# A change to a kernel

A Trainium2 kernel in Tile for eight cores. Each change is traced through the code before it is run; then its result is given, and at the end why.

## The inputs

From the reference program:

~~~python
D_MODEL = 1024
BATCH = 1
SEQ = 1024
DEPTH = 1
MEM_LEN = 256
N_MLSTM_HEADS = 4
MLSTM_HEAD_DIM = 128
MLSTM_WIDTH = N_MLSTM_HEADS * MLSTM_HEAD_DIM
CONV_WIDTH = 4
MLSTM_CHUNK = 128
N_DIFF_HEADS = 4
DIFF_QK_DIM = 64
DIFF_V_DIM = 2 * DIFF_QK_DIM
DIFF_WIDTH = N_DIFF_HEADS * DIFF_V_DIM
Q_BLOCK = 128
N_MEM_HEADS = 4
MEM_HEAD_DIM = 128
MEM_WIDTH = N_MEM_HEADS * MEM_HEAD_DIM
MIX_WIDTH = MLSTM_WIDTH + DIFF_WIDTH + MEM_WIDTH
IN_WIDTHS = (MLSTM_WIDTH, MLSTM_WIDTH, MLSTM_WIDTH,
             2 * N_DIFF_HEADS * DIFF_QK_DIM, 2 * N_DIFF_HEADS * DIFF_QK_DIM, DIFF_WIDTH, DIFF_WIDTH,
             MEM_WIDTH, MEM_WIDTH)
IN_WIDTH = 4608
NORM_EPS = 1e-6
kernel_name = 'hybrid_mlstm_diffattn_memxattn'
_first_inputs = setup_float32
_narrow_inputs = setup_float32
~~~

The reference program's inputs, by name, type and shape, before any split over the cores:

~~~text
x: bfloat16 [1, 1024, 1024]
mem: bfloat16 [1, 256, 1024]
norm_g: bfloat16 [1, 1024]
w_in: bfloat16 [1, 1024, 4608]
conv_w: bfloat16 [1, 4, 512]
conv_b: bfloat16 [1, 512]
wq_m: bfloat16 [1, 4, 128, 128]
wk_m: bfloat16 [1, 4, 128, 128]
wv_m: bfloat16 [1, 4, 128, 128]
w_if: bfloat16 [1, 1536, 8]
b_if: bfloat16 [1, 8]
mnorm_g: bfloat16 [1, 512]
skip_m: bfloat16 [1, 512]
lam_q1: bfloat16 [1, 64]
lam_k1: bfloat16 [1, 64]
lam_q2: bfloat16 [1, 64]
lam_k2: bfloat16 [1, 64]
dnorm_g: bfloat16 [1, 512]
mem_norm_g: bfloat16 [1, 1024]
w_mem_kv: bfloat16 [1, 1024, 1024]
w_out: bfloat16 [1, 1536, 1024]
final_g: bfloat16 [1024]
~~~

## The kernel

This version passes the check below. Parts that the changes do not touch are left out, as marked.

~~~python
from collections import deque
from concourse import mybir, bass
from concourse.libnrt import PhysicalAddress, get_dma_mask_from_physical, logical_to_physical_core_id
from concourse.masks import make_identity
BF = mybir.dt.bfloat16
F32 = mybir.dt.float32
ALU = mybir.AluOpType
ACTF = mybir.ActivationFunctionType
AX = mybir.AxisListType
ENG = mybir.EngineType
GROUPS = [list(range(8))]
NEG = -1.0e30
EPS = 1e-6
HF = (slice(0, 512), slice(512, 1024))
def input_shard_spec():
    return {"x": (None, ("core_a", "core_b", "hbm"), None)}
def bc(ap, shape):
    return ap.to_broadcast(shape)
class Ctx:
    pass
class Banks:
    def __init__(self, nc, ps, wsb, hT):
        self.nc, self.ps, self.wsb, self.hT, self.q = nc, ps, wsb, hT, deque()
    def bank(self, name, shape=(128, 512), dt=F32):
        return self.ps.tile(list(shape), dt, name=name, tag="b", bufs=6)
    def add(self, cost, fn):
        self.q.append((cost, fn))
    def fill(self, t):
        while self.q and t > 0:
            cost, fn = self.q.popleft()
            fn()
            t -= cost
    def projB(self, i, evac, name):
        for hf in range(2):
            box = []
            def step(k, hf=hf, box=box):
                if k == 0:
                    box.append(self.bank("%s%d" % (name, hf)))
                self.nc.tensor.matmul(box[0][:], self.wsb[:, i, k], self.hT[:, k, HF[hf]], start=(k == 0), stop=(k == 7))
            for k in range(8):
                self.add(0.263, lambda k=k, step=step: step(k))
            self.add(0, lambda hf=hf, box=box: evac(hf, box[0]))
    def projA(self, i, evac, name):
        for g in range(2):
            box = []
            def step(c, k, g=g, box=box):
                if not box:
                    box.append(self.bank("%s%d" % (name, g), (128, 4, 128)))
                t0 = (4 * g + c) * 128
                self.nc.tensor.matmul(box[0][:, c], self.hT[:, k, t0:t0 + 128], self.wsb[:, i, k],
                                      start=(k == 0), stop=(k == 7))
            for c in range(4):
                for k in range(8):
                    self.add(0.066, lambda c=c, k=k, step=step: step(c, k))
            self.add(0, lambda g=g, box=box: evac(g, box[0]))
    def silu2(self, i, th, z, name):
        def evac(h, p):
            self.nc.scalar.activation(out=th[:, HF[h]], in_=p[:], func=ACTF.Tanh, scale=0.5)
            self.nc.vector.scalar_tensor_tensor(out=z[:, HF[h]], in0=th[:, HF[h]], scalar=1.0, in1=p[:],
                                                op0=ALU.add, op1=ALU.mult)
        self.projB(i, evac, name)
def kernel(tc, ins, outs):
# ... lines 63 to 65 left out
    SYNC_DEP = mybir.DependencyInfo(mybir.DependencyClass.Sync, mybir.DependencyReason.DATA)
    def rows(ap, k):
        return ap.rearrange("(k p) c -> p k c", p=128)
    g = Ctx()
    with tc.sbuf_pool(name="pool", bufs=1) as pool, tc.psum_pool(name="ps", bufs=1) as ps:
        def sb(shape, dt, name):
            return pool.tile(shape, dt, name=name)
        xs = sb([128, 1024], BF, "xs")
# ... lines 74 to 83 left out
        hcol = head * 128
        wsb = sb([128, 5, 8, 128], BF, "wsb")
        w_in = ins["w_in"][0]
        def load_w(i):
            if i == 3:
                off = hcol + (1 - role) * 512 + 3072
            elif i == 4:
                off = hcol + 4096
            else:
                off = hcol + role * 1536 + 512 * i
            return nc.sync.dma_start(out=wsb[:, i], in_=rows(w_in[:, bass.ds(off, 128)], 8))
        load_w(0)
        load_w(1)
# ... lines 97 to 101 left out
        ident = sb([128, 128], BF, "ident")
        make_identity(nc, ident[:])
        identf = sb([128, 128], F32, "identf")
        nc.gpsimd.tensor_copy(identf[:], ident[:])
        nc.gpsimd.dma_start(out=prm[0:4, :], in_=ins["conv_w"][0][:, bass.ds(hcol, 128)])
        for r, n in ((4, "mnorm_g"), (5, "skip_m"), (6, "dnorm_g"), (7, "conv_b")):
            nc.gpsimd.dma_start(out=prm[r:r + 1, :], in_=ins[n][:, bass.ds(hcol, 128)])
        maskT = sb([128, 128], BF, "maskT")
        nc.vector.memset(maskT[:], 0.0)
        nc.gpsimd.affine_select(out=maskT[:], in_=maskT[:], compare_op=ALU.is_ge, fill=NEG, base=0,
                                pattern=[[1, 128]], channel_multiplier=-1)
        junk = sb([128, 1024], F32, "junk")
# ... lines 114 to 116 left out
        mine = sb([128, 8, 128], BF, "mine")
        hT = sb([128, 8, 1024], BF, "hT")
        hT4 = hT[:].rearrange("p k (r t) -> p k r t", t=128)
        prmT = sb([128, 8], F32, "prmT_sb")
        mss = sb([128, 6], F32, "mss")
# ... lines 122 to 126 left out
        brow = sb([8, 512], BF, "brow")
        mgh = sb([128, 2], F32, "mgh")
        p0 = sb([128, 1028], BF, "p0")
        Q = [sb([128, 1024], BF, "Q%d" % m) for m in range(2)]
        K = [sb([128, 1024], BF, "K%d" % m) for m in range(2)]
        nmz = sb([128, 8, 128], BF, "nmz")
        recv = sb([128, 8, 16], F32, "recv")
        ycall = sb([128, 8, 128], BF, "ycall")
        half = (slice(0, 64), slice(64, 128))
        w_out_sb = sb([128, 12, 1024], BF, "w_out_sb")
        fgb = sb([128, 1024], BF, "fgb")
        yT = sb([128, 8, 128], BF, "yT")
        yall = sb([128, 8, 128], BF, "yall")
        yc = sb([128, 4, 128], BF, "yc")
        yo = sb([128, 1024], BF, "yo")
        yy = sb([128, 8, 1024], BF, "yy")
        with tc.collective(replica_groups=GROUPS, shared_outs=[hT[:], recv[:], ycall[:], yall[:], yy[:]], sems=15) as cc:
            g.cc = cc
            B = Banks(nc, ps, wsb, hT)
            with tc.manual_schedule(engines={ENG.PE, ENG.Activation, ENG.DVE}):
                nc.scalar.activation(out=junk[:, 0:512], in_=xs[:, 0:512], func=ACTF.Square, accum_out=ssa[:, 0:1])
                nc.vector.scalar_tensor_tensor(out=junk[:, 512:], in0=xs[:, 512:], scalar=1.0, in1=xs[:, 512:],
                                               op0=ALU.mult, op1=ALU.mult, accum_out=ssa[:, 1:2])
                nc.vector.tensor_scalar(ssa[:, 1:2], ssa[:, 1:2], 1.0 / 1024, EPS, ALU.mult, ALU.add)
                nc.scalar.activation(out=ssa[:, 2:3], in_=ssa[:, 0:1], func=ACTF.Sqrt, scale=1.0 / 1024, bias=ssa[:, 1:2])
                nc.vector.reciprocal(ssa[:, 3:4], ssa[:, 2:3])
                wps = B.bank("wps")
                def warm_pe(n, wps=wps):
                    for _ in range(n):
                        nc.tensor.matmul(wps[:], ident[:], xs[:, 0:512], start=True, stop=True)
                for hf in range(2):
                    nc.vector.tensor_scalar(xn[:, HF[hf]], xs[:, HF[hf]], ssa[:, 3:4], None, ALU.mult)
                warm_pe(3)
                pg_ps = B.bank("pg_ps", (128, 16), BF)
                nc.tensor.transpose(pg_ps[:], prg[:], ident[0:16, 0:16])
                nc.scalar.copy(gT_[:], pg_ps[:])
                xT = []
                for c in range(4):
                    p = B.bank("xT%d" % c, (128, 2, 128), BF)
                    for k in range(2):
                        nc.tensor.transpose(p[:, k], xn[:, (2 * c + k) * 128:(2 * c + k + 1) * 128], ident[:])
                    xT.append(p)
                warm_pe(5)
                for a in range(2):
                    nc.scalar.activation(out=junk[:], in_=mem[:, a], func=ACTF.Square, accum_out=mss[:, a:a + 1])
                if True:
                    for c in range(4):
                        sl = slice(2 * c, 2 * c + 2)
                        nc.vector.tensor_tensor(out=mine[:, sl], in0=xT[c][:],
                                                in1=bc(gT_[:, sl].unsqueeze(2), [128, 2, 128]), op=ALU.mult)
                        inc = cc.remote_dma_broadcast_einops(hT4[:, sl], mine[:, sl], remote_sem=cc.sems[c],
                                                             repeat="R p k f -> S p k R f")
                    trig0 = cc.triggers[0]
                    nc.vector.tensor_scalar(mss[:, 0:2], mss[:, 0:2], 1.0 / 1024, EPS, ALU.mult, ALU.add)
                    nc.scalar.activation(out=mss[:, 2:4], in_=mss[:, 0:2], func=ACTF.Sqrt)
                    nc.scalar.activation(out=warm[:, 0:1], in_=warm[:, 1:2], func=ACTF.Tanh)
                    nc.vector.reciprocal(mss[:, 4:6], mss[:, 2:4])
                    for a in range(2):
                        nc.vector.tensor_scalar(mn[a][:], mem[:, a], mss[:, 4 + a:5 + a], None, ALU.mult)
                    nc.vector.memset(wg[:], 0.0)
                    nc.vector.memset(p0[:, 0:4], 0.0)
                    nc.vector.tensor_scalar(brow[:], bc(identf[0:8, 7:8], [8, 512]), 0.5, None, ALU.mult)
                    for a in range(2):
                        mp = B.bank("mp%d" % a, (128, 8, 128), BF)
                        for k in range(8):
                            nc.tensor.transpose(mp[:, k], mn[a][:, k * 128:(k + 1) * 128], ident[:])
                        nc.vector.tensor_tensor(out=memT[:, :, a * 128:(a + 1) * 128], in0=mp[:],
                                                in1=bc(gT_[:, 8:16].unsqueeze(2), [128, 8, 128]), op=ALU.mult)
                    pt_ps = B.bank("prmT", (128, 8), BF)
                    nc.tensor.transpose(pt_ps[:], prm[:], ident[0:8, 0:8])
                    nc.scalar.copy(prmT[:], pt_ps[:])
                    warm_pe(2)
                    for j in range(4):
                        nc.vector.tensor_scalar(diagw[:, j], ident[:], prmT[:, j:j + 1], 0.5, ALU.mult, ALU.mult)
                    nc.vector.tensor_scalar(mgh[:], prmT[:, 4:6], 0.5, None, ALU.mult)
                    for m in range(2):
                        o = half[1 - m]
                        nc.gpsimd.memset(Q[m][o, :], 0.0)
                        nc.gpsimd.memset(K[m][o, :], 0.0)
                        nc.gpsimd.memset(K[m][o.start:o.start + 1, :], 1.0)
                    nc.gpsimd.memset(nmz[:], 0.0)
                    for c in range(4):
                        cc.wait_inc(cc.sems[c], inc, acquire=[hT4[:, 2 * c:2 * c + 2]])
                    xp = [ps.tile([128, 512], F32, name="p0_ps%d" % hf, tag="po", bufs=2) for hf in range(2)]
                    for k, hf in [(k, hf) for k in range(6) for hf in range(2)] + [(6, 0), (7, 0), (6, 1), (7, 1)]:
                        nc.tensor.matmul(xp[hf][:], wsb[:, 0, k], hT[:, k, HF[hf]], start=(k == 0), stop=(k == 7))
                    nc.scalar.copy(p0[:, 4:516], xp[0][:])
                    nc.vector.tensor_copy(p0[:, 516:772], xp[1][:, 0:256])
                    nc.scalar.copy(p0[:, 772:1028], xp[1][:, 256:512])
            def after_bcast(dma):
                tc.add_manual_dep(dma.ins, trig0.ins.name, SYNC_DEP, reason="queue behind gather")
                return dma
            def load_tail(trig):
                ds = [nc.sync.dma_start(out=w_out_sb[:, 4 * i:4 * i + 4], in_=rows(ins["w_out"][0][i * 512:(i + 1) * 512, :], 4))
                      for i in (2, 0, 1)]
                ds.append(nc.sync.dma_start(out=fgb[:], in_=ins["final_g"][:].unsqueeze(0).to_broadcast([128, 1024])))
                for d in ds:
                    tc.add_manual_dep(d.ins, trig.ins.name, SYNC_DEP, reason="queue order")
            for n, v in list(locals().items()):
                setattr(g, n, v)
            def send_y(r):
                cc.remote_dma_broadcast_einops(yall[:], yT[:], remote_sem=cc.sems[r + 4], rearrange="R f S t -> S f R t")
            def mul_yc():
                cc.wait_inc(cc.sems[5], 16, acquire=[ycall[:]])
                nc.gpsimd.tensor_tensor(out=yc[:], in0=ycall[:, 0:4], in1=ycall[:, 4:8], op=ALU.mult)
            def wait_y():
                cc.wait_inc(cc.sems[6], 8, acquire=[yall[:, 4:8]])
                cc.wait_inc(cc.sems[7], 8, acquire=[yall[:, 0:4]])
            g.send_y, g.wait_y, g.mul_yc = send_y, wait_y, mul_yc
            with tc.If(pid < 4) as cmp:
                with tc.sbuf_pool(name="mpool", bufs=1) as ap:
                    mlstm_arm(tc, nc, ins, g, ap)
            with cmp.Else():
                cc.wait_inc(cc.sems[4], 8, acquire=[recv[:]])
                with tc.sbuf_pool(name="dpool", bufs=1) as ap:
                    diff_arm(tc, nc, ins, g, ap)
            with tc.manual_schedule(engines={ENG.PE, ENG.Activation, ENG.DVE}):
                po = [ps.tile([128, 512], F32, name="po%d" % hf, tag="po", bufs=2) for hf in range(2)]
                for hf in range(2):
                    nc.tensor.matmul(po[hf][:], ident[:], xs[:, HF[hf]], start=True, stop=False)
                for r in range(4):
                    for hf in range(2):
                        nc.tensor.matmul(po[hf][:], yc[:, r], w_out_sb[:, 8 + r, HF[hf]], start=False, stop=False)
                for r in range(4, 8):
                    for hf in range(2):
                        nc.tensor.matmul(po[hf][:], yall[:, r], w_out_sb[:, r, HF[hf]], start=False, stop=False)
                for hf in range(2):
                    for r in range(4):
                        nc.tensor.matmul(po[hf][:], yall[:, r], w_out_sb[:, r, HF[hf]], start=False, stop=(r == 3))
                ss2 = sb([128, 6], F32, "ss2")
                pf = sb([128, 1024], F32, "pf")
                nc.scalar.activation(out=junk[:, HF[0]], in_=po[0][:], func=ACTF.Square, accum_out=ss2[:, 0:1])
                nc.vector.tensor_tensor(out=pf[:, HF[0]], in0=po[0][:], in1=fgb[:, HF[0]], op=ALU.mult)
                nc.vector.tensor_scalar(ss2[:, 2:3], ss2[:, 0:1], 1.0 / 1024, EPS, ALU.mult, ALU.add)
                nc.scalar.activation(out=junk[:, HF[1]], in_=po[1][:], func=ACTF.Square, accum_out=ss2[:, 1:2])
                nc.scalar.activation(out=ss2[:, 3:4], in_=ss2[:, 1:2], func=ACTF.Sqrt, scale=1.0 / 1024, bias=ss2[:, 2:3])
                nc.vector.tensor_tensor(out=pf[:, HF[1]], in0=po[1][:], in1=fgb[:, HF[1]], op=ALU.mult)
                nc.vector.reciprocal(ss2[:, 4:5], ss2[:, 3:4])
                nc.scalar.activation(out=yo[:, HF[0]], in_=pf[:, HF[0]], func=ACTF.Copy, scale=ss2[:, 4:5])
                nc.vector.tensor_scalar(yo[:, HF[1]], pf[:, HF[1]], ss2[:, 4:5], None, ALU.mult)
            if True:
                for arm in tc.SwitchCoreId([ENG.Pool], n=128):
                    rank = arm.logical % 8
                    phys = lambda r: logical_to_physical_core_id(arm.logical - rank + r, arm.node_id_4, trn_type="TRN2")
                    d = phys(0)
                    pa = PhysicalAddress.from_phys(d)
                    if rank != 0:
                        cc.remote_dma(yy[:, rank], yo[:], remote_sem=cc.sems[7 + rank], pid=pa.pnc, routing_id=pa.rid,
                                      dma_engine_mask=get_dma_mask_from_physical(arm.pa.phys, d))
                    else:
                        cc.wait_entry_barrier(synchronizes=[yy[:]])
                        for r in range(1, 8):
                            n = bin(get_dma_mask_from_physical(phys(r), d)).count("1")
                            cc.wait_inc(cc.sems[7 + r], n, acquire=[yy[:, r]])
        with tc.If(pid == 0):
            nc.scalar.dma_start(out=out[0, 0:128, :], in_=yo[:])
            for r in (4, 5, 6, 7, 1, 2, 3):
                eng = nc.sync if r % 2 else nc.scalar
                eng.dma_start(out=out[0, r * 128:(r + 1) * 128, :], in_=yy[:, r])
def mlstm_arm(tc, nc, ins, g, pool):
    cc = g.cc
    sb = lambda shape, dt, name: pool.tile(shape, dt, name=name)
    ident, identf, maskT, wm, wg, memT, mgh = g.ident, g.identf, g.maskT, g.wm, g.wg, g.memT, g.mgh
    recv, yT, ycall, hT, xm = g.recv, g.yT, g.ycall, g.hT, g.p0
    SC = 128.0 ** -0.5
    B = g.B
    bank, add, fill, mm = B.bank, B.add, B.fill, nc.tensor.matmul
    bsel = sb([128, 8], BF, "bsel")
    nc.sync.dma_start(out=bsel[:], in_=ins["b_if"][:, :].to_broadcast([128, 8]))
# ... lines 296 to 303 left out
    ones_bf = sb([128, 128], BF, "ones_bf")
    nc.gpsimd.memset(ones_bf[:], 1.0)
    onesf = sb([128, 128], F32, "onesf")
    nc.gpsimd.memset(onesf[:], 1.0)
# ... lines 308 to 322 left out
    thc = sb([128, 1024], BF, "thc")
    gsb = sb([128, 8, 16], F32, "gsb")
    kn = sb([128, 8, 128], BF, "kn")
    va = sb([128, 8, 129], BF, "va")
    nc.gpsimd.memset(va[:, :, 128:129], 1.0)
    qT = sb([128, 1024], BF, "qT")
    kT = sb([128, 1024], BF, "kT")
    scb = sb([128, 8, 128], BF, "scb")
    tho = sb([128, 8, 128], BF, "tho")
    thz = sb([128, 1024], BF, "thz")
# ... lines 333 to 340 left out
    pT = sb([128, 2, 1024], BF, "pT")
# ... lines 342 to 344 left out
    warm2 = sb([128, 1], F32, "warm2")
    def q_rows(lhs, rhs, evac, name):
        for h in range(2):
            def go(h=h):
                p = bank("%s%d" % (name, h), (128, 4, 128))
                for c in range(4):
                    mm(p[:, c], lhs(4 * h + c), rhs(4 * h + c), start=True, stop=True)
                evac(h, p)
            add(0.27, go)
    def q_cols(w, src, evac, name):
        for hf in range(2):
            def go(hf=hf):
                p = bank("%s%d" % (name, hf))
                mm(p[:], w, src[:, HF[hf]], start=True, stop=True)
                evac(hf, p)
            add(0.263, go)
    def act_copy(dst, scale=1.0):
        return lambda h, p: nc.scalar.activation(out=dst(h), in_=p[:], func=ACTF.Copy, scale=scale)
    def dve_copy(dst, scale=1.0):
        return lambda h, p: nc.vector.tensor_scalar(dst(h), p[:], scale, None, ALU.mult)
    with tc.manual_schedule(engines={ENG.PE, ENG.Activation, ENG.DVE, ENG.Pool}):
        cv = []
        for hf in range(2):
# ... lines 368 to 376 left out
        for hf in range(2):
# ... lines 378 to 402 left out
        def km_go():
            p = bank("km_ps", (128, 256))
            for k in range(8):
                mm(p[:], wkv[:, 0, k], memT[:, k], start=(k == 0), stop=(k == 7))
            nc.scalar.copy(kmT[:], p[:])
        def vm_go(a):
            p = bank("vm_ps%d" % a, (128, 128))
            for k in range(8):
                mm(p[:], memT[:, k, a * 128:(a + 1) * 128], wkv[:, 1, k], start=(k == 0), stop=(k == 7))
            nc.scalar.copy(vm[:, a, 0:128], p[:])
        def ms_go(i):
            p = bank("ms_ps%d" % i, (128, 2, 256))
            for c in range(2):
                t0 = (i * 2 + c) * 128
                mm(p[:, c], qcT[:, t0:t0 + 128], kmT[:], start=True, stop=True)
            nc.vector.tensor_reduce(out=mxn[:, i * 2:i * 2 + 2], in_=p[:], axis=AX.X, op=ALU.max, negate=True)
            for c in range(2):
                nc.gpsimd.tensor_scalar(dgm[:, 2 * i + c], ident[:], mxn[:, 2 * i + c:2 * i + c + 1], 1.0, ALU.mult, ALU.mult)
        def zm_ev(h, p):
            nc.scalar.activation(out=thz[:, HF[h]], in_=p[:], func=ACTF.Tanh, scale=0.5)
            nc.vector.scalar_tensor_tensor(out=zm[:, HF[h]], in0=thz[:, HF[h]], scalar=1.0, in1=p[:], op0=ALU.add, op1=ALU.mult)
# ... lines 424 to 430 left out
        fill(100)
        cc.wait_inc(cc.sems[4], 8, acquire=[recv[:]])
        gw = sb([128, 10, 8], F32, "gw")
        fa, fe, fl_, lf, P_, F_, u = (gw[:, i] for i in range(7))
        gts = sb([128, 16], F32, "gts")
        R_ = sb([128, 9], F32, "R_")
# ... lines 437 to 451 left out
        def kT_ev(h):
            nc.vector.tensor_scalar(kT[:, HF[h]], kTp[h][:], SC, None, ALU.mult)
# ... lines 454 to 492 left out
        E = sb([128, 4, 8], F32, "E")
# ... lines 494 to 496 left out
        D = sb([128, 8, 128], BF, "D")
        W = sb([128, 8, 128], BF, "W")
# ... lines 499 to 524 left out
        def kv(lo, hi):
            for c in range(lo, hi):
                mm(kvp[c // 3][:, c % 3], kn[:, c], vw[:, c], start=True, stop=True)
        def cf(c):
            k = kvp[c // 3][:, c % 3]
            if c == 0:
                nc.vector.tensor_copy(Cf[:, 0], k)
            else:
                nc.vector.scalar_tensor_tensor(out=Cf[:, c], in0=Cf[:, c - 1], scalar=dec[:, c:c + 1], in1=k,
                                               op0=ALU.mult, op1=ALU.add)
            nc.gpsimd.tensor_copy(Cb[:, c], Cf[:, c])
        def w_go(h):
            nc.vector.tensor_tensor(out=W[:, 4 * h:4 * h + 4], in0=scp[h][:], in1=D[:, 4 * h:4 * h + 4], op=ALU.mult)
        def mst_go(a, hf):
            st = bank("mst%d_%d" % (a, hf))
            mm(st[:], kmT[:, a * 128:(a + 1) * 128], qcT[:, HF[hf]], start=True, stop=False)
            mm(st[:], ones_bf[:], dgm[:].rearrange("p c t -> p (c t)")[:, HF[hf]], start=False, stop=True)
            nc.scalar.activation(out=pT[:, a, HF[hf]], in_=st[:], func=ACTF.Exp)
        def av_go(c0):
            cs = range(c0, min(c0 + 3, 8))
            n = len(cs)
            p = bank("oc%d" % c0, (128, 3, 129))
            for c in cs:
                for a in range(2):
                    mm(p[:, c - c0], pT[:, a, c * 128:(c + 1) * 128], vm[:, a], start=(a == 0), stop=(a == 1))
            nc.vector.reciprocal(rdc[:, c0:c0 + n], p[:, 0:n, 128])
            for c in cs:
                nc.scalar.activation(out=ocn[:, c], in_=p[:, c - c0, 0:128], func=ACTF.Copy, scale=rdc[:, c:c + 1])
        def oct_go():
            p = bank("ocT", (128, 8, 128), BF)
            for c in range(8):
                nc.tensor.transpose(p[:, c], ocn[:, c], ident[:])
            nc.scalar.activation(out=ycT[:], in_=p[:], func=ACTF.Copy, scale=0.5)
            cc.remote_dma_broadcast_einops(ycall[:], ycT[:], remote_sem=cc.sems[5], rearrange="R f S t -> S f R t")
# ... lines 559 to 571 left out
        for hf in range(2):
# ... lines 573 to 619 left out
        nc.vector.scalar_tensor_tensor(out=hs[:, 3], in0=hs[:, 2], scalar=-1.0, in1=rd[:, 5], op0=ALU.mult, op1=ALU.mult)
        g.warm_pe(5, bank("wps2"))
        yn = sb([128, 8, 128], BF, "yn")
        yp = [bank("yp%d" % h, (128, 4, 128), BF) for h in range(2)]
        for c in range(4):
            nc.vector.tensor_scalar(yn[:, c], ht[:, c], hs[:, 2, c:c + 1], rd[:, 5, c:c + 1], ALU.subtract, ALU.mult)
            nc.scalar.activation(out=yn[:, 4 + c], in_=ht[:, 4 + c], func=ACTF.Identity, scale=rd[:, 5, 4 + c:5 + c],
                                 bias=hs[:, 3, 4 + c:5 + c])
        for c in range(8):
            nc.tensor.transpose(yp[c // 4][:, c % 4], yn[:, c], ident[:])
        t1 = sb([128, 1024], BF, "t1")
        yTf = yT[:].rearrange("p c t -> p (c t)")
        for hf in range(2):
            nc.vector.scalar_tensor_tensor(out=t1[:, HF[hf]], in0=yp[hf][:].rearrange("p c t -> p (c t)"), scalar=mgh[:, 0:1],
# ... lines 634 to 638 left out
def diff_arm(tc, nc, ins, g, pool):
    cc = g.cc
    sb = lambda shape, dt, name: pool.tile(shape, dt, name=name)
    ident, maskT, Q, K, half, nmz, p0, yT, ycall = g.ident, g.maskT, g.Q, g.K, g.half, g.nmz, g.p0, g.yT, g.ycall
    B = g.B
    bank, add, fill, mm = B.bank, B.add, B.fill, nc.tensor.matmul
    def bank2(name, shape=(128, 512), dt=F32):
        return g.ps.tile(list(shape), dt, name=name, tag="po", bufs=2)
    lv = sb([128, 4, 64], BF, "lv")
    for j, n in enumerate(("lam_q1", "lam_k1", "lam_q2", "lam_k2")):
        nc.sync.dma_start(out=lv[:, j], in_=ins[n][:, :].to_broadcast([128, 64]))
# ... lines 650 to 653 left out
    lp = sb([128, 2, 64], F32, "lp")
    lm = sb([128, 4], F32, "lm")
    dg = sb([128, 1], F32, "dg")
    mask = sb([128, 128], BF, "mask")
    nc.gpsimd.memset(mask[:], 0.0)
    nc.gpsimd.affine_select(out=mask[:], in_=mask[:], compare_op=ALU.is_ge, fill=NEG, base=0,
                            pattern=[[-1, 128]], channel_multiplier=1)
    va = sb([128, 8, 129], BF, "vda")
    nc.gpsimd.memset(va[:, :, 128:129], 1.0)
    od = sb([128, 8, 128], F32, "od")
    oss = sb([128, 4, 8], F32, "oss")
    rdn = sb([128, 8, 2], F32, "rdn")
    dj = sb([128, 128], F32, "dj")
    nm2 = sb([128, 2, 8, 2], F32, "nm2")
    thz, zd, thc, zc = (sb([128, 1024], BF, n) for n in ("thz", "zd", "thc", "zc"))
    warm2 = sb([128, 1], F32, "warm2")
    nlam = lm[:, 2:3]
    mhalf = sb([128, 1], F32, "mhalf")
    nc.gpsimd.memset(mhalf[:], -0.5)
    def S(j):
        t = slice(j * 128, (j + 1) * 128)
        n = (j + 1) * 128
        for m in range(2):
            h = half[m]
            col = 64 if m == 0 else 0
            parts = range(0, n, 512)
            for g0 in parts:
                g1 = min(g0 + 512, n)
                last = g1 == n
                p = bank("s%d_%d_%d" % (j, m, g0))
                mm(p[:, 0:g1 - g0], Q[m][h, t], K[m][h, g0:g1], start=True, stop=not last)
                if last:
                    mm(p[:, g1 - g0 - 128:g1 - g0], ident[:], g_mask, start=False, stop=True)
                dst = nm2[:, m, j, g0 // 512:g0 // 512 + 1] if len(parts) > 1 else nmz[:, j, col:col + 1]
                nc.vector.tensor_reduce(out=dst, in_=p[:, 0:g1 - g0], axis=AX.X, op=ALU.max, negate=True)
            if len(parts) > 1:
                nc.vector.tensor_tensor(out=nmz[:, j, col:col + 1], in0=nm2[:, m, j, 0:1], in1=nm2[:, m, j, 1:2], op=ALU.min)
    def M(j):
        t = slice(j * 128, (j + 1) * 128)
        p = bank2("mx%d" % j, (128, 128))
        mm(p[:], nmz[:, j], ident[:], start=True, stop=True)
        nc.vector.tensor_copy(Q[0][64:65, t], p[64:65, :])
        nc.scalar.copy(Q[1][0:1, t], p[0:1, :])
    pTs = {}
    def T(j):
        t = slice(j * 128, (j + 1) * 128)
        for m in range(2):
            pT = pool.tile([128, 1024], BF, name="pT%d_%d" % (j, m), tag="pTd", bufs=4)
            pTs[j, m] = pT
            for i0 in range(0, j + 1, 4):
                i1 = min(i0 + 4, j + 1)
                st = bank("st%d_%d_%d" % (j, m, i0), (128, 4, 128))
                for i in range(i0, i1):
                    mm(st[:, i - i0], K[m][:, i * 128:(i + 1) * 128], Q[m][:, t], start=True, stop=(i < j))
                    if i == j:
                        mm(st[:, i - i0], ident[:], maskT[:], start=False, stop=True)
                nc.scalar.activation(out=pT[:, i0 * 128:i1 * 128].rearrange("p (c t) -> p c t", t=128), in_=st[:, 0:i1 - i0], func=ACTF.Exp)
    def A(j):
        o = bank2("o%d" % j, (128, 2, 129))
        for m in range(2):
            for i in range(j + 1):
                mm(o[:, m], pTs[j, m][:, i * 128:(i + 1) * 128], va[:, i], start=(i == 0), stop=(i == j))
        nc.vector.reciprocal(rdn[:, j], o[:, :, 128])
        nc.vector.tensor_scalar(rdn[:, j, 1:2], rdn[:, j, 1:2], nlam, None, ALU.mult)
        nc.scalar.activation(out=od[:, j], in_=o[:, 0, 0:128], func=ACTF.Copy, scale=rdn[:, j, 0:1])
        nc.vector.scalar_tensor_tensor(out=od[:, j], in0=o[:, 1, 0:128], scalar=rdn[:, j, 1:2], in1=od[:, j],
                                       op0=ALU.mult, op1=ALU.add)
        nc.vector.scalar_tensor_tensor(out=dj[:], in0=od[:, j], scalar=1.0, in1=od[:, j],
                                       op0=ALU.mult, op1=ALU.mult, accum_out=oss[:, 0, j:j + 1])
        nc.gpsimd.tensor_scalar(oss[:, 1, j:j + 1], oss[:, 0, j:j + 1], 1.0 / 128, EPS, ALU.mult, ALU.add)
        nc.gpsimd.tensor_tensor(out=oss[:, 2, j:j + 1], in0=oss[:, 1, j:j + 1], in1=mhalf[:], op=ALU.pow)
    on = sb([128, 8, 128], BF, "on")
    ops = {}
    def Y1(j):
        nc.vector.tensor_scalar(on[:, j], od[:, j], oss[:, 2, j:j + 1], None, ALU.mult)
        ops[j] = bank2("op%d" % j, (128, 128), BF)
        nc.tensor.transpose(ops[j][:], on[:, j], ident[:])
    def Y2(j):
        nc.vector.scalar_tensor_tensor(out=yT[:, j], in0=ops[j][:], scalar=dg[:], in1=zd[:, j * 128:(j + 1) * 128],
                                       op0=ALU.mult, op1=ALU.mult)
    g_mask = mask[:]
    with tc.manual_schedule(engines={ENG.PE, ENG.Activation, ENG.DVE, ENG.Pool}):
        for m in range(2):
            nc.vector.tensor_scalar(Q[m][half[m], :], p0[half[m], 4:1028], 0.125, None, ALU.mult)
        def k_ev(h, p):
            nc.vector.tensor_copy(K[0][half[0], HF[h]], p[half[0], :])
            nc.scalar.copy(K[1][half[1], HF[h]], p[half[1], :])
        B.projB(1, k_ev, "k_ps")
        fill(100)
        for j in range(2):
            nc.vector.tensor_tensor(out=lp[:, j], in0=lv[:, 2 * j], in1=lv[:, 2 * j + 1], op=ALU.mult)
        nc.vector.tensor_reduce(out=lm[:, 0:2], in_=lp[:], axis=AX.X, op=ALU.add)
        nc.scalar.activation(out=lm[:, 0:2], in_=lm[:, 0:2], func=ACTF.Exp)
        nc.vector.tensor_scalar(lm[:, 2:3], lm[:, 1:2], lm[:, 0:1], -0.2, ALU.subtract, ALU.add)
        nc.vector.tensor_scalar(dg[:], g.prmT[:, 6:7], 0.5 * 0.8, None, ALU.mult)
        B.projA(2, lambda h, p: nc.scalar.copy(va[:, 4 * h:4 * h + 4, 0:128], p[:]), "v_ps")
        fill(0.7)
        S(0)
        S(1)
        fill(1.2)
        M(0)
        S(2)
        M(1)
        fill(100)
        def send_zc():
            cc.remote_dma_broadcast_einops(ycall[:], zc[:].rearrange("p (c t) -> p c t", t=128), remote_sem=cc.sems[5],
                                           rearrange="R f S t -> S f R t")
        B.silu2(4, thc, zc, "zc_ps")
        add(0, send_zc)
        B.silu2(3, thz, zd, "zd_ps")
        for j in range(8):
            if j + 3 < 8:
                S(j + 3)
            T(j)
            if j + 2 < 8:
                M(j + 2)
            fill(1.4)
            if j:
                A(j - 1)
            for i in ((), (), (), (), (), (0, 1), (2, 3), (4,))[j]:
                Y1(i)
            for i in ((), (), (), (), (), (0, 1), (2, 3), (4,))[j]:
                Y2(i)
        fill(100)
        nc.scalar.activation(out=warm2[:], in_=lm[:, 0:1], func=ACTF.Sqrt)
        A(7)
        Y1(5)
        Y1(6)
        Y2(5)
        Y2(6)
        Y1(7)
        Y2(7)
        g.mul_yc()
        g.send_y(2)
        g.wait_y()
~~~

## The check

Each version is built for the chip and then run in the instruction-level simulator with its race detector on. The run must end, and the outputs must be finite and agree with the reference within bounds. A version can fail by a data race, a semaphore race, a deadlock, NaN or inf, wrong values, a read of memory that it has not written, or a refusal by the build. The simulator fills memory that was never written with NaN and refuses most reads of bytes that still belong to an earlier tile. Tile gives a tile its slot at its first write; tiles of one tag take their slots in the order in which the code first writes them, while other ready work may be reordered; a deadlock over slots is found when the kernel is built.

## Change 1, to the kernel above

~~~diff
--- before.py
+++ after.py
@@ -19,10 +19,11 @@
 class Ctx:
     pass
 class Banks:
-    def __init__(self, nc, ps, wsb, hT):
+    def __init__(self, nc, ps, wsb, hT, bufs):
+        self.bufs = bufs
         self.nc, self.ps, self.wsb, self.hT, self.q = nc, ps, wsb, hT, deque()
     def bank(self, name, shape=(128, 512), dt=F32):
-        return self.ps.tile(list(shape), dt, name=name, tag="b", bufs=6)
+        return self.ps.tile(list(shape), dt, name=name, tag="b", bufs=self.bufs)
     def add(self, cost, fn):
         self.q.append((cost, fn))
     def fill(self, t):
@@ -67,7 +68,7 @@
     def rows(ap, k):
         return ap.rearrange("(k p) c -> p k c", p=128)
     g = Ctx()
-    with tc.sbuf_pool(name="pool", bufs=1) as pool, tc.psum_pool(name="ps", bufs=1) as ps:
+    with tc.sbuf_pool(name="pool", bufs=1) as pool:
         def sb(shape, dt, name):
             return pool.tile(shape, dt, name=name)
         xs = sb([128, 1024], BF, "xs")
@@ -127,9 +128,6 @@
         brow = sb([8, 512], BF, "brow")
         mgh = sb([128, 2], F32, "mgh")
         p0 = sb([128, 1028], BF, "p0")
-        Q = [sb([128, 1024], BF, "Q%d" % m) for m in range(2)]
-        K = [sb([128, 1024], BF, "K%d" % m) for m in range(2)]
-        nmz = sb([128, 8, 128], BF, "nmz")
         recv = sb([128, 8, 16], F32, "recv")
         ycall = sb([128, 8, 128], BF, "ycall")
         half = (slice(0, 64), slice(64, 128))
@@ -142,8 +140,8 @@
         yy = sb([128, 8, 1024], BF, "yy")
         with tc.collective(replica_groups=GROUPS, shared_outs=[hT[:], recv[:], ycall[:], yall[:], yy[:]], sems=15) as cc:
             g.cc = cc
-            B = Banks(nc, ps, wsb, hT)
-            with tc.manual_schedule(engines={ENG.PE, ENG.Activation, ENG.DVE}):
+            with tc.psum_pool(name="ps", bufs=1) as ps, tc.manual_schedule(engines={ENG.PE, ENG.Activation, ENG.DVE}):
+                B = Banks(nc, ps, wsb, hT, 6)
                 nc.scalar.activation(out=junk[:, 0:512], in_=xs[:, 0:512], func=ACTF.Square, accum_out=ssa[:, 0:1])
                 nc.vector.scalar_tensor_tensor(out=junk[:, 512:], in0=xs[:, 512:], scalar=1.0, in1=xs[:, 512:],
                                                op0=ALU.mult, op1=ALU.mult, accum_out=ssa[:, 1:2])
@@ -151,12 +149,12 @@
                 nc.scalar.activation(out=ssa[:, 2:3], in_=ssa[:, 0:1], func=ACTF.Sqrt, scale=1.0 / 1024, bias=ssa[:, 1:2])
                 nc.vector.reciprocal(ssa[:, 3:4], ssa[:, 2:3])
                 wps = B.bank("wps")
-                def warm_pe(n, wps=wps):
+                def warm_pe(n, wps):
                     for _ in range(n):
                         nc.tensor.matmul(wps[:], ident[:], xs[:, 0:512], start=True, stop=True)
                 for hf in range(2):
                     nc.vector.tensor_scalar(xn[:, HF[hf]], xs[:, HF[hf]], ssa[:, 3:4], None, ALU.mult)
-                warm_pe(3)
+                warm_pe(3, wps)
                 pg_ps = B.bank("pg_ps", (128, 16), BF)
                 nc.tensor.transpose(pg_ps[:], prg[:], ident[0:16, 0:16])
                 nc.scalar.copy(gT_[:], pg_ps[:])
@@ -166,7 +164,7 @@
                     for k in range(2):
                         nc.tensor.transpose(p[:, k], xn[:, (2 * c + k) * 128:(2 * c + k + 1) * 128], ident[:])
                     xT.append(p)
-                warm_pe(5)
+                warm_pe(5, wps)
                 for a in range(2):
                     nc.scalar.activation(out=junk[:], in_=mem[:, a], func=ACTF.Square, accum_out=mss[:, a:a + 1])
                 if True:
@@ -195,16 +193,10 @@
                     pt_ps = B.bank("prmT", (128, 8), BF)
                     nc.tensor.transpose(pt_ps[:], prm[:], ident[0:8, 0:8])
                     nc.scalar.copy(prmT[:], pt_ps[:])
-                    warm_pe(2)
+                    warm_pe(2, wps)
                     for j in range(4):
                         nc.vector.tensor_scalar(diagw[:, j], ident[:], prmT[:, j:j + 1], 0.5, ALU.mult, ALU.mult)
                     nc.vector.tensor_scalar(mgh[:], prmT[:, 4:6], 0.5, None, ALU.mult)
-                    for m in range(2):
-                        o = half[1 - m]
-                        nc.gpsimd.memset(Q[m][o, :], 0.0)
-                        nc.gpsimd.memset(K[m][o, :], 0.0)
-                        nc.gpsimd.memset(K[m][o.start:o.start + 1, :], 1.0)
-                    nc.gpsimd.memset(nmz[:], 0.0)
                     for c in range(4):
                         cc.wait_inc(cc.sems[c], inc, acquire=[hT4[:, 2 * c:2 * c + 2]])
                     xp = [ps.tile([128, 512], F32, name="p0_ps%d" % hf, tag="po", bufs=2) for hf in range(2)]
@@ -234,14 +226,16 @@
                 cc.wait_inc(cc.sems[7], 8, acquire=[yall[:, 0:4]])
             g.send_y, g.wait_y, g.mul_yc = send_y, wait_y, mul_yc
             with tc.If(pid < 4) as cmp:
-                with tc.sbuf_pool(name="mpool", bufs=1) as ap:
+                with tc.sbuf_pool(name="mpool", bufs=1) as ap, tc.psum_pool(name="mps", bufs=1) as g.ps:
+                    g.B = Banks(nc, g.ps, wsb, hT, 8)
                     mlstm_arm(tc, nc, ins, g, ap)
             with cmp.Else():
                 cc.wait_inc(cc.sems[4], 8, acquire=[recv[:]])
-                with tc.sbuf_pool(name="dpool", bufs=1) as ap:
+                with tc.sbuf_pool(name="dpool", bufs=1) as ap, tc.psum_pool(name="dps", bufs=1) as g.ps:
+                    g.B = Banks(nc, g.ps, wsb, hT, 4)
                     diff_arm(tc, nc, ins, g, ap)
-            with tc.manual_schedule(engines={ENG.PE, ENG.Activation, ENG.DVE}):
-                po = [ps.tile([128, 512], F32, name="po%d" % hf, tag="po", bufs=2) for hf in range(2)]
+            with tc.psum_pool(name="tps", bufs=1) as ps, tc.manual_schedule(engines={ENG.PE, ENG.Activation, ENG.DVE}):
+                po = [ps.tile([128, 512], F32, name="po%d" % hf) for hf in range(2)]
                 for hf in range(2):
                     nc.tensor.matmul(po[hf][:], ident[:], xs[:, HF[hf]], start=True, stop=False)
                 for r in range(4):
@@ -280,7 +274,7 @@
                             cc.wait_inc(cc.sems[7 + r], n, acquire=[yy[:, r]])
         with tc.If(pid == 0):
             nc.scalar.dma_start(out=out[0, 0:128, :], in_=yo[:])
-            for r in (4, 5, 6, 7, 1, 2, 3):
+            for r in (1, 2, 3, 4, 5, 6, 7):
                 eng = nc.sync if r % 2 else nc.scalar
                 eng.dma_start(out=out[0, r * 128:(r + 1) * 128, :], in_=yy[:, r])
 def mlstm_arm(tc, nc, ins, g, pool):
@@ -639,11 +633,9 @@
 def diff_arm(tc, nc, ins, g, pool):
     cc = g.cc
     sb = lambda shape, dt, name: pool.tile(shape, dt, name=name)
-    ident, maskT, Q, K, half, nmz, p0, yT, ycall = g.ident, g.maskT, g.Q, g.K, g.half, g.nmz, g.p0, g.yT, g.ycall
+    ident, p0, yT, ycall, half = g.ident, g.p0, g.yT, g.ycall, g.half
     B = g.B
     bank, add, fill, mm = B.bank, B.add, B.fill, nc.tensor.matmul
-    def bank2(name, shape=(128, 512), dt=F32):
-        return g.ps.tile(list(shape), dt, name=name, tag="po", bufs=2)
     lv = sb([128, 4, 64], BF, "lv")
     for j, n in enumerate(("lam_q1", "lam_k1", "lam_q2", "lam_k2")):
         nc.sync.dma_start(out=lv[:, j], in_=ins[n][:, :].to_broadcast([128, 64]))
@@ -658,86 +650,88 @@
     nc.gpsimd.memset(mask[:], 0.0)
     nc.gpsimd.affine_select(out=mask[:], in_=mask[:], compare_op=ALU.is_ge, fill=NEG, base=0,
                             pattern=[[-1, 128]], channel_multiplier=1)
-    va = sb([128, 8, 129], BF, "vda")
-    nc.gpsimd.memset(va[:, :, 128:129], 1.0)
-    od = sb([128, 8, 128], F32, "od")
-    oss = sb([128, 4, 8], F32, "oss")
-    rdn = sb([128, 8, 2], F32, "rdn")
-    dj = sb([128, 128], F32, "dj")
-    nm2 = sb([128, 2, 8, 2], F32, "nm2")
-    thz, zd, thc, zc = (sb([128, 1024], BF, n) for n in ("thz", "zd", "thc", "zc"))
-    warm2 = sb([128, 1], F32, "warm2")
-    nlam = lm[:, 2:3]
     mhalf = sb([128, 1], F32, "mhalf")
     nc.gpsimd.memset(mhalf[:], -0.5)
+    va = sb([128, 8, 128], BF, "vda")
+    kT = sb([128, 1024], BF, "kTd")
+    on = sb([128, 8, 128], BF, "on")
+    nmx = sb([128, 8, 2], F32, "nmx")
+    ls = sb([128, 8, 2], F32, "ls")
+    rl = sb([128, 8, 2], F32, "rl")
+    cf = sb([128, 8], F32, "cf")
+    oss = sb([128, 4, 8], F32, "oss")
+    dj = sb([128, 128], F32, "dj")
+    thz, zd, thc, zc = (sb([128, 1024], BF, n) for n in ("thz", "zd", "thc", "zc"))
+    nlam = lm[:, 2:3]
+    P, pds, pdTs, os_, ops = {}, {}, {}, {}, {}
+    def exp_go(j, m, src, n):
+        nc.scalar.activation(out=P[j][:, m, 0:n], in_=src, func=ACTF.Exp, bias=nmx[:, j, m:m + 1], accum_out=ls[:, j, m:m + 1])
     def S(j):
-        t = slice(j * 128, (j + 1) * 128)
+        t = slice(4 + j * 128, 4 + (j + 1) * 128)
         n = (j + 1) * 128
+        P[j] = pool.tile([128, 2, 1024], BF, name="P%d" % j, tag="P", bufs=3)
+        tile_ = None
         for m in range(2):
             h = half[m]
-            col = 64 if m == 0 else 0
-            parts = range(0, n, 512)
-            for g0 in parts:
+            if j < 4:
+                tile_ = tile_ or g.ps.tile([128, 2, 512], F32, name="s%d" % j, tag="s", bufs=2)
+                dst = tile_[:, m]
+            else:
+                dst = g.ps.tile([128, 1024], F32, name="s%d_%d" % (j, m), tag="s", bufs=2)
+            for g0 in range(0, n, 512):
                 g1 = min(g0 + 512, n)
-                last = g1 == n
-                p = bank("s%d_%d_%d" % (j, m, g0))
-                mm(p[:, 0:g1 - g0], Q[m][h, t], K[m][h, g0:g1], start=True, stop=not last)
-                if last:
-                    mm(p[:, g1 - g0 - 128:g1 - g0], ident[:], g_mask, start=False, stop=True)
-                dst = nm2[:, m, j, g0 // 512:g0 // 512 + 1] if len(parts) > 1 else nmz[:, j, col:col + 1]
-                nc.vector.tensor_reduce(out=dst, in_=p[:, 0:g1 - g0], axis=AX.X, op=ALU.max, negate=True)
-            if len(parts) > 1:
-                nc.vector.tensor_tensor(out=nmz[:, j, col:col + 1], in0=nm2[:, m, j, 0:1], in1=nm2[:, m, j, 1:2], op=ALU.min)
-    def M(j):
-        t = slice(j * 128, (j + 1) * 128)
-        p = bank2("mx%d" % j, (128, 128))
-        mm(p[:], nmz[:, j], ident[:], start=True, stop=True)
-        nc.vector.tensor_copy(Q[0][64:65, t], p[64:65, :])
-        nc.scalar.copy(Q[1][0:1, t], p[0:1, :])
-    pTs = {}
+                mm(dst[:, g0:g1], p0[h, t], kT[h, g0:g1], start=True, stop=(g1 < n))
+            mm(dst[:, n - 128:n], ident[:], mask[:], start=False, stop=True)
+            if j >= 4:
+                nc.vector.tensor_reduce(out=nmx[:, j, m:m + 1], in_=dst[:, 0:n], axis=AX.X, op=ALU.max, negate=True)
+                exp_go(j, m, dst[:, 0:n], n)
+        if j < 4:
+            nc.vector.tensor_reduce(out=nmx[:, j], in_=tile_[:, :, 0:n], axis=AX.X, op=ALU.max, negate=True)
+            for m in range(2):
+                exp_go(j, m, tile_[:, m, 0:n], n)
+    def C(j):
+        n = (j + 1) * 128
+        nc.vector.reciprocal(rl[:, j], ls[:, j])
+        nc.vector.scalar_tensor_tensor(out=cf[:, j:j + 1], in0=ls[:, j, 0:1], scalar=nlam, in1=rl[:, j, 1:2], op0=ALU.mult, op1=ALU.mult)
+        pds[j] = pool.tile([128, 1024], BF, name="pd%d" % j, tag="pd", bufs=2)
+        nc.gpsimd.scalar_tensor_tensor(out=pds[j][:, 0:n], in0=P[j][:, 1, 0:n], scalar=cf[:, j:j + 1], in1=P[j][:, 0, 0:n],
+                                       op0=ALU.mult, op1=ALU.add)
     def T(j):
-        t = slice(j * 128, (j + 1) * 128)
-        for m in range(2):
-            pT = pool.tile([128, 1024], BF, name="pT%d_%d" % (j, m), tag="pTd", bufs=4)
-            pTs[j, m] = pT
-            for i0 in range(0, j + 1, 4):
-                i1 = min(i0 + 4, j + 1)
-                st = bank("st%d_%d_%d" % (j, m, i0), (128, 4, 128))
-                for i in range(i0, i1):
-                    mm(st[:, i - i0], K[m][:, i * 128:(i + 1) * 128], Q[m][:, t], start=True, stop=(i < j))
-                    if i == j:
-                        mm(st[:, i - i0], ident[:], maskT[:], start=False, stop=True)
-                nc.scalar.activation(out=pT[:, i0 * 128:i1 * 128].rearrange("p (c t) -> p c t", t=128), in_=st[:, 0:i1 - i0], func=ACTF.Exp)
+        n = (j + 1) * 128
+        p = bank("pT%d" % j, (128, 1024), BF)
+        for i in range(j + 1):
+            mm_t = slice(i * 128, (i + 1) * 128)
+            nc.tensor.transpose(p[:, mm_t], pds[j][:, mm_t], ident[:])
+        pdTs[j] = pool.tile([128, 1024], BF, name="pdT%d" % j, tag="pdT", bufs=2)
+        if j < 3:
+            nc.scalar.copy(pdTs[j][:, 0:n], p[:, 0:n])
+        else:
+            h = (j + 1) // 2 * 128
+            nc.scalar.copy(pdTs[j][:, 0:h], p[:, 0:h])
+            nc.vector.tensor_copy(pdTs[j][:, h:n], p[:, h:n])
     def A(j):
-        o = bank2("o%d" % j, (128, 2, 129))
-        for m in range(2):
-            for i in range(j + 1):
-                mm(o[:, m], pTs[j, m][:, i * 128:(i + 1) * 128], va[:, i], start=(i == 0), stop=(i == j))
-        nc.vector.reciprocal(rdn[:, j], o[:, :, 128])
-        nc.vector.tensor_scalar(rdn[:, j, 1:2], rdn[:, j, 1:2], nlam, None, ALU.mult)
-        nc.scalar.activation(out=od[:, j], in_=o[:, 0, 0:128], func=ACTF.Copy, scale=rdn[:, j, 0:1])
-        nc.vector.scalar_tensor_tensor(out=od[:, j], in0=o[:, 1, 0:128], scalar=rdn[:, j, 1:2], in1=od[:, j],
-                                       op0=ALU.mult, op1=ALU.add)
-        nc.vector.scalar_tensor_tensor(out=dj[:], in0=od[:, j], scalar=1.0, in1=od[:, j],
-                                       op0=ALU.mult, op1=ALU.mult, accum_out=oss[:, 0, j:j + 1])
+        o = os_[j] = bank("o%d" % j, (128, 128))
+        for i in range(j + 1):
+            mm(o[:], pdTs[j][:, i * 128:(i + 1) * 128], va[:, i], start=(i == 0), stop=(i == j))
+        nc.scalar.activation(out=dj[:], in_=o[:], func=ACTF.Square, scale=rl[:, j, 0:1], accum_out=oss[:, 0, j:j + 1])
         nc.gpsimd.tensor_scalar(oss[:, 1, j:j + 1], oss[:, 0, j:j + 1], 1.0 / 128, EPS, ALU.mult, ALU.add)
         nc.gpsimd.tensor_tensor(out=oss[:, 2, j:j + 1], in0=oss[:, 1, j:j + 1], in1=mhalf[:], op=ALU.pow)
-    on = sb([128, 8, 128], BF, "on")
-    ops = {}
     def Y1(j):
-        nc.vector.tensor_scalar(on[:, j], od[:, j], oss[:, 2, j:j + 1], None, ALU.mult)
-        ops[j] = bank2("op%d" % j, (128, 128), BF)
+        nc.vector.tensor_scalar(on[:, j], os_[j][:], oss[:, 2, j:j + 1], rl[:, j, 0:1], ALU.mult, ALU.mult)
+        ops[j] = bank("op%d" % j, (128, 128), BF)
         nc.tensor.transpose(ops[j][:], on[:, j], ident[:])
     def Y2(j):
         nc.vector.scalar_tensor_tensor(out=yT[:, j], in0=ops[j][:], scalar=dg[:], in1=zd[:, j * 128:(j + 1) * 128],
                                        op0=ALU.mult, op1=ALU.mult)
-    g_mask = mask[:]
+    def send_zc():
+        cc.remote_dma_broadcast_einops(ycall[:], zc[:].rearrange("p (c t) -> p c t", t=128), remote_sem=cc.sems[5],
+                                       rearrange="R f S t -> S f R t")
     with tc.manual_schedule(engines={ENG.PE, ENG.Activation, ENG.DVE, ENG.Pool}):
-        for m in range(2):
-            nc.vector.tensor_scalar(Q[m][half[m], :], p0[half[m], 4:1028], 0.125, None, ALU.mult)
         def k_ev(h, p):
-            nc.vector.tensor_copy(K[0][half[0], HF[h]], p[half[0], :])
-            nc.scalar.copy(K[1][half[1], HF[h]], p[half[1], :])
+            if h:
+                nc.vector.tensor_scalar(kT[:, HF[h]], p[:], 0.125, None, ALU.mult)
+            else:
+                nc.scalar.activation(out=kT[:, HF[h]], in_=p[:], func=ACTF.Copy, scale=0.125)
         B.projB(1, k_ev, "k_ps")
         fill(100)
         for j in range(2):
@@ -747,42 +741,29 @@
         nc.vector.tensor_scalar(lm[:, 2:3], lm[:, 1:2], lm[:, 0:1], -0.2, ALU.subtract, ALU.add)
         nc.vector.tensor_scalar(dg[:], g.prmT[:, 6:7], 0.5 * 0.8, None, ALU.mult)
         B.projA(2, lambda h, p: nc.scalar.copy(va[:, 4 * h:4 * h + 4, 0:128], p[:]), "v_ps")
-        fill(0.7)
-        S(0)
-        S(1)
-        fill(1.2)
-        M(0)
-        S(2)
-        M(1)
-        fill(100)
-        def send_zc():
-            cc.remote_dma_broadcast_einops(ycall[:], zc[:].rearrange("p (c t) -> p c t", t=128), remote_sem=cc.sems[5],
-                                           rearrange="R f S t -> S f R t")
         B.silu2(4, thc, zc, "zc_ps")
         add(0, send_zc)
         B.silu2(3, thz, zd, "zd_ps")
-        for j in range(8):
-            if j + 3 < 8:
-                S(j + 3)
-            T(j)
-            if j + 2 < 8:
-                M(j + 2)
-            fill(1.4)
-            if j:
-                A(j - 1)
-            for i in ((), (), (), (), (), (0, 1), (2, 3), (4,))[j]:
-                Y1(i)
-            for i in ((), (), (), (), (), (0, 1), (2, 3), (4,))[j]:
-                Y2(i)
-        fill(100)
-        nc.scalar.activation(out=warm2[:], in_=lm[:, 0:1], func=ACTF.Sqrt)
-        A(7)
-        Y1(5)
-        Y1(6)
-        Y2(5)
-        Y2(6)
-        Y1(7)
-        Y2(7)
+        FA = (1.5, 1.5, 1.5, 0.7, 0.7, 0.7, 0.5, 0.5, 0.5, 0, 0, 0, 0)
+        for j in range(13):
+            if j < 8:
+                S(j)
+            if 0 <= j - 1 < 8:
+                C(j - 1)
+            fill(FA[j])
+            if 0 <= j - 2 < 8:
+                T(j - 2)
+            fill(FA[j])
+            if 0 <= j - 3 < 8:
+                A(j - 3)
+            if j == 8:
+                fill(100)
+            if 0 <= j - 4 < 8:
+                Y1(j - 4)
+            if j == 8:
+                Y2(0), Y2(1), Y2(2), Y2(3), Y2(4)
+            elif j > 8:
+                Y2(j - 4)
         g.mul_yc()
         g.send_y(2)
         g.wait_y()
~~~

### Trace

1. Hunks in order.
- `Banks` takes `bufs`; tag "b" gets that many PSUM slots.
- The kernel-wide `ps` pool is removed. A pool "ps" covers the prologue only (b 6, po 2), "mps" the mLSTM arm (b 8), "dps" the diff arm (b 4 plus "s"), "tps" the tail (po0, po1).
- `Q`, `K`, `nmz` and their Pool memsets go.
- `warm_pe` takes its bank as an argument.
- The final output DMAs run r = 1..7.
- `diff_arm`: `bank2` and `M` go. `S` writes natural-order scores into tag "s", `exp_go` fills tag "P" (3 slots), `C` makes tag "pd" (2), `T` transposes through a "b" bank into tag "pdT" (2), and `A`, `Y1`, `Y2` use "b" banks.
- The driver becomes a 13-trip pipeline; the Q scale moves to `kT`.

2. Bank totals. PSUM has 8 banks of 2 KiB per partition (the Trainium skill, PSUM page). The prologue has 6 + 2 = 8. In dps, "s" is [128, 1024] F32 = 4096 B, so 2 banks, times 2 bufs = 4; with b 4 that makes 8. mps has 8 for "b" alone. Any other PSUM tag in the mLSTM arm would overflow it, but the printed lines of that arm use only `bank`; part of it is left out, so nothing more is said of it. The tail has 2.

3. Do `po0` and `po1` share one slot, having no tag and bufs=1? The helper `sb` allocates `xs`, `wsb` and `hT` through one untagged statement with bufs=1, and all live together. So the name separates untagged tiles, and the two po tiles are separate.

4. Names. `setattr(g, n, v)` sets `g.ps` and `g.B` to prologue objects, but `with ... as g.ps` and `g.B = Banks(...)` replace them before each arm starts, and `diff_arm` reads `B = g.B` after that. The later `warm_pe(5, bank("wps2"))` supplies its bank. No printed reader of the removed `g.Q`, `g.K` or `g.nmz` remains.

5. `S` operands. `p0[h, t]` with t = 4 + 128j has columns 4..1027 at most, written by the three prologue copies. `kT` halves are written by `k_ev` on both trips, and `fill(100)` issues them before S(0). The 0.125 is applied once, now on K. For j = 0, n = 128: one matmul with stop False, then the mask matmul. For j = 4, n = 640: columns 0:512 close their group, 512:640 stays open and the mask closes 512:640 in bank 2. For j = 7 the mask falls on 896:1024. m = 0 and m = 1 use separate banks in both forms, so no `start` clears the other's bits. The DVE or ACT read spans two banks for j >= 4; the advanced-details page allows one instruction to read several banks.

6. Values. P_m = exp(s − max), `ls` its row sum. `cf` = ls0·nlam/ls1, so pd = P0 + cf·P1, and times rl0 this is P0/l0 + nlam·P1/l1. `A` squares o·rl0; `Y1` multiplies by rl0 and the norm factor. The algebra holds. Columns of P, pd and pdT beyond n are not read. The Pool `scalar_tensor_tensor` has SBUF operands only, so the PSUM ban does not touch it; the Trainium skill does not say more on that opcode.

7. SBUF rotations. P[j+3] is written on trip j+3, after C(j) on trip j+1. pd[j+2] is written on trip j+3, its slot's reader T(j) is on trip j+2. pdT[j+2] is written on trip j+4, A(j) reads on trip j+3. "s" tiles are read within their own S. All of these releases precede the reuse in program order.

8. The "b" tag has 4 slots, and now serves fills, pT, o and op. Who holds one for how long? pT(j) is freed by the copies in T(j). o(j) is written by A(j) on trip j+3 and last read by Y1(j) on trip j+4. op(j) is written by Y1(j) on trip j+4 and freed by Y2(j). But `Y2` does not run until `if j == 8: Y2(0), Y2(1), Y2(2), Y2(3), Y2(4)`.

9. Fills first, since they also hold banks. The v steps number 64 at 0.066: 46 on trip 0, 18 on trip 1. Then come 32 steps at 0.263: 2 and 6 on trip 1, 12 on trip 2, 6 on trip 3, 6 on trip 4, total 32. The second zd bank opens on trip 3, and its evacuation entry is left for trip 5's first `fill(0.7)`.

10. Running the slots:
- Trip 3: T(1), then A(0) opens o0; held: zd1, o0.
- Trip 4: T(2) uses a third slot and frees it. A(1) opens o1. Y1(0) opens op0 and reads o0. Held: zd1, o1, op0.
- Trip 5: the fill frees zd1; T(3) passes. A(2) opens o2; Y1(1) opens op1, freeing o1. Held: op0, op1, o2.
- Trip 6: T(4) takes and frees the fourth slot. A(3) opens o3 in it, now op0, op1, o2, o3. Y1(2) first reads o2 on DVE, which frees it, so op2 can be written. Held: op0, op1, op2, o3, four of four.
- Trip 7: T(5) calls `bank("pT5", ...)`, a fifth tile.

11. Can any of the four be released before pT5 is written? o3 is freed by Y1(3), which stands after T(5) in trip 7. op0, op1 and op2 are freed by Y2 on trip 8. All of these are DVE instructions. Ahead of them in DVE order is `nc.vector.tensor_copy(pdTs[j][:, h:n], p[:, h:n])` for j = 5, which reads pT5. That waits for the PE transposes of pT5, which wait for a slot. PE waits on DVE, and DVE on PE.

12. Could Y2(0) be moved ahead? Its inputs `zd`, `dg` and op0 are ready by trip 7. But the block is `tc.manual_schedule` with PE, Activation, DVE and Pool listed, so these engines follow the written order. Reordering there would open the cycle. Y1(3) moved alone would not suffice for long: op3 would take o3's slot at once, leaving four op tiles held.

13. Remaining places. The output order change in the `pid == 0` block moves only reads of `yy` after their waits. `mul_yc`, `send_y(2)` and `wait_y` are unchanged, and `send_zc` is still queued once, after both zc evacuations. The removed Sqrt warm-up had no reader.

14. Weighing. The arithmetic, bank sizes and SBUF rotations hold. The one fault is a slot cycle in tag "b": four slots held by op0, op1, op2 and o3 when pT5 asks for a fifth, with every release behind pT5's own DVE copy. It lies on the written path and does not depend on timing. Slot deadlocks are found while the kernel is built, so the forecast is a deadlock there, ahead of any run.

Verdict before the run: it deadlocks (chance of passing: 4 in 100).

### Result

The version was refused by the build.

~~~text
ValueError: I-1003: Engine Pool is invalid for TensorScalarPtr instruction. Must be DVE. A scalar_tensor_tensor runs only on the Vector engine (DVE), and the compiler refuses the program. Use nc.vector.scalar_tensor_tensor
~~~

## Trying a fix

The message refuses a `TensorScalarPtr` on Pool: `scalar_tensor_tensor` runs only on DVE. The only printed Pool call of that opcode is in `C(j)`, where the change writes `pds[j]` through `nc.gpsimd`. Step 6 cleared it on its SBUF operands alone. Naming `nc.vector` keeps the fused operation; a Pool `tensor_scalar` plus `tensor_tensor` would need a temporary. Two further faults sit behind the refusal. Step 10's four slots of tag "b", op0, op1, op2 and o3, block pT5. Also, `elif j > 8` calls `Y2(8)` on trip 12, but `Y1` fills only `ops[0]` to `ops[7]`. The repair must free each op bank on its own trip and bound `Y2`, so `Y2(j - 4)` joins `Y1(j - 4)` under its guard.

~~~diff
--- before.py
+++ after.py
@@ -695,5 +695,5 @@
         nc.vector.scalar_tensor_tensor(out=cf[:, j:j + 1], in0=ls[:, j, 0:1], scalar=nlam, in1=rl[:, j, 1:2], op0=ALU.mult, op1=ALU.mult)
         pds[j] = pool.tile([128, 1024], BF, name="pd%d" % j, tag="pd", bufs=2)
-        nc.gpsimd.scalar_tensor_tensor(out=pds[j][:, 0:n], in0=P[j][:, 1, 0:n], scalar=cf[:, j:j + 1], in1=P[j][:, 0, 0:n],
+        nc.vector.scalar_tensor_tensor(out=pds[j][:, 0:n], in0=P[j][:, 1, 0:n], scalar=cf[:, j:j + 1], in1=P[j][:, 0, 0:n],
                                        op0=ALU.mult, op1=ALU.add)
     def T(j):
@@ -761,7 +761,4 @@
             if 0 <= j - 4 < 8:
                 Y1(j - 4)
-            if j == 8:
-                Y2(0), Y2(1), Y2(2), Y2(3), Y2(4)
-            elif j > 8:
                 Y2(j - 4)
         g.mul_yc()
~~~

DVE accepts the opcode, and each op bank is now released before the next `T`. At most zd1, o0, o1 and op0 share the four slots, on trip 4. Early `Y2(0)` reads the first half of `zd`, evacuated on trip 3; the second half follows on trip 5, before `Y2(4)` on trip 8. The added DVE work waits only for earlier exponentials and transposes. The remaining risk is the left-out mLSTM lines under the 8-bank pool, and the SBUF total; a pass is likely. Chance of passing: 76 in 100.

The patched version passed the check.

The pass confirms that the build accepts the blend on DVE; the patched version was not run on a chip. The patch cures the refusal. It gives up the blend's Pool placement and the grouped first five `Y2` calls, and no run tested the `Y2` hunk alone.

"would need a temporary" is false: `pds[j]` could hold the product and take the sum in place. "At most zd1, o0, o1 and op0" overcounts: DVE frees o0 before op0 is written, leaving three. "The repair must free each op bank on its own trip" is too strict: `Y2(j - 5)` placed after `Y1(j - 4)`, one trip later, would keep one op bank between trips and still leave `T` a slot.

## Why change 1 failed

A `scalar_tensor_tensor` is a DVE instruction, whatever its shapes, values or slots. The rule comes from the message. The GPSIMD page's bar on PSUM is a separate rule, which SBUF operands satisfy. Before the change nothing printed asked Pool for this opcode: the printed `scalar_tensor_tensor` calls stood on `nc.vector`, and the `nc.gpsimd` calls of `diff_arm` were only memsets, the mask select, `tensor_scalar` and `tensor_tensor`.

On a chip. The build refuses this version, so no program exists and nothing reaches a chip.

The trace in hindsight. Step 6 went wrong. It tested only whether the operands of the Pool `scalar_tensor_tensor` lie in PSUM, and went on with the opcode's legality on Pool assumed. Its clause that nothing more is said on that opcode is false too: the VectorE page lists `scalar_tensor_tensor` among the instructions whose SBUF input start partitions the compiler back end compares. The printed code gave the warning: the passing kernel's printed Pool arithmetic is `tensor_scalar`, `tensor_tensor` and `tensor_copy`. An opcode new to Pool deserved an open doubt. Step 14's "The one fault is a slot cycle" is therefore false. It is false on a second count, because no step follows trip 12, where `Y2` lacks the guard that `Y1` has and asks for a ninth tile. The refusal came first, so that call was not reached.

The cycle of steps 8 to 11 recounts correctly under the stated slot rule. The refusal neither confirms nor refutes it, and no run had the blend on DVE with the old `Y2` order. The patched version lacks that hold: each op bank is opened and read on one trip, so none is kept for the next.

To carry over. When a change puts an opcode on an engine where the printed passing code never uses it, as `scalar_tensor_tensor` on Pool here, check that the engine accepts the opcode at all before checking its operands' memory. SBUF operands satisfy the PSUM ban and nothing more.
